# A change to a kernel

A Trainium2 kernel in raw Bass for eight cores. Each change is traced through the code before it is run; then its result is given, and at the end why.

## The reference

~~~python
import jax, jax.numpy as jnp
from jax import lax
import numpy as np
D_MODEL = 1024
BATCH = 1
SEQ = 512
DEPTH = 2
N_A_LAYERS = DEPTH // 2
CONV_WIDTH = 3
PATTERNS = ((128, 1), (512, 4), (2048, 16))
N_GROUPS = len(PATTERNS)
H_G = 8
HEAD_DIM = 64
D_FF = 4 * D_MODEL
EPS = 1e-5
ALIBI_MAX_BIAS = 8.0
NEG_INF = -1e30
kernel_name = 'yoco_shortconv_dilated_attn_trunk'
def rmsnorm(x, g):
    xf = x.astype(jnp.float32)
    y = xf * lax.rsqrt(jnp.mean(xf * xf, axis=-1, keepdims=True) + EPS)
    return (y * g.astype(jnp.float32)).astype(x.dtype)
def short_conv_mixer(h, w_in, conv_w, w_out):
    S = h.shape[1]
    b, c, u = jnp.split(h @ w_in, 3, axis=-1)
    up = jnp.pad(c * u, ((0, 0), (CONV_WIDTH - 1, 0), (0, 0)))
    conv = sum(conv_w[k] * up[:, CONV_WIDTH - 1 - k: CONV_WIDTH - 1 - k + S] for k in range(CONV_WIDTH))
    return (b * conv) @ w_out
def padded_len(S, window):
    return -(-S // window) * window
def to_blocks(t, dilation, blk, seq_pad):
    B, S = t.shape[:2]
    t = jnp.pad(t, [(0, 0), (0, seq_pad - S)] + [(0, 0)] * (t.ndim - 2))
    return t.reshape(B, seq_pad // (dilation * blk), blk, dilation, *t.shape[2:])
def kv_context(tb):
    prev = jnp.pad(tb, [(0, 0), (1, 0)] + [(0, 0)] * 4)[:, :-1]
    return jnp.concatenate([prev, tb], axis=2)
def dilated_branch(q, k_ctx, v_ctx, window, dilation, slopes):
    B, S, H, dh = q.shape
    blk = window // dilation
    seq_pad = padded_len(S, window)
    qb = to_blocks(q, dilation, blk, seq_pad)
    nb = qb.shape[1]
    s = jnp.einsum('bnqrhd,bnkrhd->bnrhqk', qb, k_ctx).astype(jnp.float32) * (dh ** -0.5)
    a = jnp.arange(blk)[:, None]
    c = jnp.arange(2 * blk)[None, :]
    j = blk + a - c
    n = jnp.arange(nb)[:, None, None]
    valid = (j >= 0) & (j <= blk) & ((n > 0) | (c >= blk))
    bias = -slopes[:, None, None] * (dilation * j).astype(jnp.float32)
    s = jnp.where(valid[None, :, None, None], s + bias, NEG_INF)
    lse = jax.nn.logsumexp(s, axis=-1)
    p = jnp.exp(s - lse[..., None]).astype(v_ctx.dtype)
    o = jnp.einsum('bnrhqk,bnkrhd->bnqrhd', p, v_ctx).reshape(B, seq_pad, H, dh)[:, :S]
    lse = jnp.transpose(lse, (0, 1, 4, 2, 3)).reshape(B, seq_pad, H)[:, :S]
    return o, lse
def setup_inputs(seed: int = 0) -> dict:
    key = jax.random.key(seed)
    ks = jax.random.split(key, 14)
    n_a = N_A_LAYERS
    n_b = DEPTH - N_A_LAYERS
    qw = N_GROUPS * H_G * HEAD_DIM
    f32 = jnp.float32
    nrm = lambda k, shape: jax.random.normal(k, shape, f32)
    return {
        'x': nrm(ks[0], (BATCH, SEQ, D_MODEL)),
        'norm_mix': 1.0 + 0.05 * nrm(ks[1], (DEPTH, D_MODEL)),
        'norm_mlp': 1.0 + 0.05 * nrm(ks[2], (DEPTH, D_MODEL)),
        'w_a_in': nrm(ks[3], (n_a, D_MODEL, 3 * D_MODEL)) * D_MODEL ** -0.5,
        'conv_w': nrm(ks[4], (n_a, CONV_WIDTH, D_MODEL)) * CONV_WIDTH ** -0.5,
        'w_a_out': nrm(ks[5], (n_a, D_MODEL, D_MODEL)) * D_MODEL ** -0.5,
        'norm_kv': 1.0 + 0.05 * nrm(ks[6], (D_MODEL,)),
        'w_kv': nrm(ks[7], (D_MODEL, 2 * qw)) * D_MODEL ** -0.5,
        'w_q': nrm(ks[8], (n_b, D_MODEL, qw)) * D_MODEL ** -0.5,
        'w_o': nrm(ks[9], (n_b, H_G * HEAD_DIM, D_MODEL)) * (H_G * HEAD_DIM) ** -0.5,
        'w_up': nrm(ks[10], (DEPTH, D_MODEL, D_FF)) * D_MODEL ** -0.5,
        'w_down': nrm(ks[11], (DEPTH, D_FF, D_MODEL)) * (0.5 * D_FF ** -0.5),
        'norm_final': 1.0 + 0.05 * nrm(ks[12], (D_MODEL,)),
    }
def reference(x, norm_mix, norm_mlp, w_a_in, conv_w, w_a_out, norm_kv, w_kv, w_q, w_o, w_up, w_down, norm_final):
    B, S, _ = x.shape
    slopes = 2.0 ** (-ALIBI_MAX_BIAS * jnp.arange(1, H_G + 1, dtype=jnp.float32) / H_G)
    h = x
    shared = []
    for l in range(DEPTH):
        if l < N_A_LAYERS:
            h = h + short_conv_mixer(rmsnorm(h, norm_mix[l]), w_a_in[l], conv_w[l], w_a_out[l])
        else:
            if l == N_A_LAYERS:
                kv = (rmsnorm(h, norm_kv) @ w_kv).reshape(B, S, N_GROUPS, 2, H_G, HEAD_DIM)
                for g, (window, dil) in enumerate(PATTERNS):
                    blk = window // dil
                    sp = padded_len(S, window)
                    shared.append((kv_context(to_blocks(kv[:, :, g, 0], dil, blk, sp)),
                                   kv_context(to_blocks(kv[:, :, g, 1], dil, blk, sp))))
            i = l - N_A_LAYERS
            q = (rmsnorm(h, norm_mix[l]) @ w_q[i]).reshape(B, S, N_GROUPS, H_G, HEAD_DIM)
            outs, lses = [], []
            for g, (window, dil) in enumerate(PATTERNS):
                o_g, lse_g = dilated_branch(q[:, :, g], shared[g][0], shared[g][1], window, dil, slopes)
                outs.append(o_g.astype(jnp.float32))
                lses.append(lse_g)
            wts = jax.nn.softmax(jnp.stack(lses), axis=0)
            o = jnp.sum(wts[..., None] * jnp.stack(outs), axis=0).astype(h.dtype)
            h = h + o.reshape(B, S, H_G * HEAD_DIM) @ w_o[i]
        hn = rmsnorm(h, norm_mlp[l])
        h = h + jnp.square(jax.nn.relu(hn @ w_up[l])) @ w_down[l]
    return rmsnorm(h, norm_final)
_drawn_inputs = setup_inputs
def setup_inputs(seed=0):
    import zlib
    import numpy as np
    out = dict(_drawn_inputs(seed))
    spreads = {}
    factors = {'norm_kv': 4.213}
    for name, (base, spread) in spreads.items():
        noise = np.random.default_rng([zlib.crc32(name.encode()), seed]).standard_normal(out[name].shape)
        drawn = base * np.exp(spread * noise) if base else spread * noise
        out[name] = __import__('jax').numpy.asarray(drawn.astype(out[name].dtype))
    for name, factor in factors.items():
        out[name] = (out[name] * factor).astype(out[name].dtype)
    return out
~~~

## The kernel

This version passes the check below. Parts that the changes do not touch are left out, as marked.

~~~python
from contextlib import ExitStack
import concourse.bass as bass
from concourse import mybir
F32 = mybir.dt.float32
F32R = mybir.dt.float32r
ALU = mybir.AluOpType
ACT = mybir.ActivationFunctionType
AX = mybir.AxisListType
P = 128
SEQ = 512
D = 1024
KC = D // P
FF = 4 * D
FC = FF // P
N_GROUPS, H_G, HEAD = 3, 8, 64
WIDTH = H_G * HEAD
PAIRS = H_G // 2
DILATIONS = (1, 4, 16)
CLASSES = 4
# ... lines 20 to 27 left out
STRIP = WINDOW // CLASSES
PITCH = (COLS + 15) // 16 * 16
ZONE = 2 * STRIP
# ... lines 31 to 33 left out
FAR_KEYS = FAR + ZONE
SCORES = 2 * FAR_KEYS + NEAR_KEYS
SCORES0 = (2 * FAR_KEYS, 0, FAR_KEYS)
BLOCKS = SCORES // P
PANEL = KC * P
RAW_RING = 12
LOOK = 4
HI_RING = LOOK + 2
HALF = PANEL // 2
# ... lines 43 to 52 left out
N_V = N_GROUPS * TILE_PANELS
WO0 = V_P0 + N_V
# ... lines 55 to 58 left out
H_PLACES, XQ_PLACES = KC * COLS // PANEL, 2 * KC * ZONE // PANEL
# ... lines 60 to 67 left out
BANKS = 4
U_IN = 0
# ... lines 70 to 74 left out
U_V = U_K + N_K
U_PV = U_V + 2 * N_GROUPS
U_UP1 = U_PV + PAIRS
U_DOWN1 = U_UP1 + UP1_TILES
EARLY, FIRST_BANKS = 4, 6
WARM_UP = 12
AHEAD = EARLY + HI_RING
MIX0, GMLP0, GKV, MIX1, GMLP1 = (n * KC for n in range(5))
# ... lines 83 to 86 left out
N_CONST = SHARED + HALO
STAT_WIDTHS = (COLS, MAIN)
# ... lines 89 to 96 left out
P_RING = 4
# ... lines 98 to 100 left out
Z_RING = 3
FIRST_SCORES, PAIR_EVERY, TURN_AFTER = N_GROUPS, 5, 3
def scores_at(t):
    pair, rest = divmod(t - FIRST_SCORES, PAIR_EVERY)
    return pair if rest == 0 and 0 <= pair < PAIRS else None
def turn_at(t):
    pair, rest = divmod(t - FIRST_SCORES, PAIR_EVERY)
# ... lines 108 to 112 left out
        place = free.pop(0)
# ... lines 114 to 117 left out
class Steps:
    def __init__(self):
        self.n = 0
    def add(self):
        self.n += 1
        return 1
def yoco_core(nc, x_t, weights, consts, dist, gain_final, ident, out_q):
    ctx = ExitStack()
    with ctx:
        base = (nc.sbuf_base + 63) // 64 * 64
        ctx.enter_context(nc.sbuf_tensor("slab", [P, (nc.sbuf_usable_end - base - 128) // 4], F32))
        end = nc.sbuf_usable_end - 64
        def place(name, shape, dt, offset):
            size = 4
            for n in shape:
                size *= n
            after = offset + (size + 31) // 32 * 32
            assert after <= end, (name, after - end)
            return nc.alloc_sbuf_tensor_at(name, [P, *shape], dtype=dt, offset=offset), after
        h, at = place("h", [KC, COLS], F32, base)
# ... lines 138 to 141 left out
        xn_hi_rows, at = place("xn_hi", [KC, PITCH], F32R, at)
# ... lines 143 to 145 left out
        z_hi, at = place("z_hi", [FC, MAIN], F32R, z_area)
# ... lines 147 to 149 left out
        w_raw, _ = place("w_raw", [RAW_RING, PANEL], F32, ring_area)
        w_lo, at = place("w_lo", [RAW_RING, PANEL], F32R, ring_area)
        w_hi, at = place("w_hi", [HI_RING, PANEL], F32R, at)
        rstd, at = place("rstd", [COLS], F32, at)
        rstd2, at = place("rstd2", [COLS], F32, at)
        sq_sum, at = place("sq_sum", [COLS], F32, at)
        sq, at = place("sq", [COLS], F32, at)
        tmp, at = place("tmp", [2, MAIN], F32, at)
        tmp2, at = place("tmp2", [COLS], F32, at)
        cst, at = place("cst", [N_CONST], F32, at)
        ones, at = place("ones", [P], F32, at)
        idn, at = place("idn", [P], F32, at)
        ms, at = place("ms", [STAT_COLS], F32, at)
        roots, at = place("roots", [STAT_COLS], F32, at)
        ms1, at = place("ms1", [1], F32, at)
        root1, at = place("root1", [1], F32, at)
        rstd1_sq, at = place("rstd1_sq", [1], F32, at)
        ss1, at = place("ss1", [3], F32, at)
        ss_final, at = place("ss_final", [2], F32, at)
        ms_first, at = place("ms_first", [1], F32, at)
        ss_head, at = place("ss_head", [H_G], F32, at)
        rec, at = place("rec", [H_G], F32, at)
        mx, at = place("mx", [H_G], F32, at)
        negm, at = place("negm", [H_G], F32, at)
# ... lines 174 to 176 left out
        cu, at = place("cu", [LAGS + HALO * FAR], F32, scratch)
        conv, at = place("conv", [3, MAIN], F32, at)
        gate, at = place("gate", [MAIN], F32, at)
        mixed, at = place("mixed", [MAIN], F32, at)
        assert at <= z_end
        xkv, at = place("xkv", [KC, 2, MAIN], F32R, x_area)
        xkv_hi, xkv_lo = (xkv[:, :, n, :] for n in range(2))
        xq_area = at
        xq_hi, at = place("xq_hi", [KC, ZONE], F32R, at)
        xq_lo, at = place("xq_lo", [KC, ZONE], F32R, at)
        xq_raw, _ = place("xq_raw", [XQ_PLACES, PANEL], F32, xq_area)
        xq_w_lo, after_xq = place("xq_w_lo", [XQ_PLACES, PANEL], F32R, xq_area)
        assert max(at, after_xq) <= x_end
# ... lines 190 to 195 stand in the diff
        o_hi, at = place("o_hi", [PAIRS, ZONE], F32R, at)
        o_lo, at = place("o_lo", [PAIRS, ZONE], F32R, at)
        dist_area = at
        far_dist, at = place("far_dist", [SCORES], F32, at)
        h_q, at = place("h_q", [KC, ZONE], F32, at)
        strip_area = at
        third_strip, at = place("third_strip", [KC, 2, STRIP], F32R, at)
        strip_part, at = place("strip_part", [WIDTH], F32, at)
        key_part, at = place("key_part", [2, FAR_KEYS], F32, at)
        assert at <= z_end
        xn1_hi, at = place("xn1_hi", [KC, ZONE], F32R, x_area)
        xn1_lo, at = place("xn1_lo", [KC, ZONE], F32R, at)
        assert at <= xq_area
        z1_hi, at = place("z1_hi", [FC, ZONE], F32R, z_area)
        z1_lo, at = place("z1_lo", [FC, ZONE], F32R, at)
        relu1, at = place("relu1", [2, HALF], F32, at)
        zz, at = place("zz", [Z_RING, HALF], F32, at)
        h2, at = place("h2", [D], F32, at)
        h2_gained, at = place("h2_gained", [D], F32, at)
        h2_sq, at = place("h2_sq", [D], F32, at)
        final, at = place("final", [D], F32, at)
        assert at <= dist_area
        h1_t, at = place("h1_t", [D], F32, dist_area)
        assert at <= strip_area
        gfin, at = place("gfin", [D], F32, strip_area)
        assert at <= z_end
        score_banks = ctx.enter_context(nc.psum_tensor("score_banks", [P, 2 * HALF], F32))
        turn_banks = ctx.enter_context(nc.psum_tensor("turn_banks", [P, 2 * HALF], F32))
        banks = [ctx.enter_context(nc.psum_tensor(f"bank{n}", [P, HALF], F32)) for n in range(BANKS)]
        stat = turn_banks[:, HALF:]
        def sem(name):
            return ctx.enter_context(nc.semaphore(name))
        half_ready = [sem(f"half_ready{n}") for n in range(EARLY)]
        half_hi, half_lo = sem("half_hi"), sem("half_lo")
        raw_ready = [sem(f"raw_ready{n}") for n in range(PLACES)]
        x_ready = [sem(f"x_ready{n}") for n in range(KC)]
        cst_ready, idn_ready, dist_ready, gfin_ready = (sem(n) for n in ("cst_ready", "idn_ready", "dist_ready",
                                                                         "gfin_ready"))
        ones_ready = sem("ones_ready")
        hi_done, lo_done, panel_done = sem("hi_done"), sem("lo_done"), sem("panel_done")
        act_freed, dve_freed = sem("act_freed"), sem("dve_freed")
        xhi_done, xn_ready = sem("xhi_done"), sem("xn_ready")
        zhi_done, z_ready = sem("zhi_done"), sem("z_ready")
        xkvhi_done, xkv_ready, xqhi_done, xq_ready = (sem(n) for n in ("xkvhi_done", "xkv_ready", "xqhi_done",
                                                                       "xq_ready"))
        mixed_ready, h_ready = sem("mixed_ready"), sem("h_ready")
        sq_step, sq_ready = sem("sq_step"), sem("sq_ready")
        x_squared = sem("x_squared")
        ss_done, std_done, inv_ready, inv_spread = (sem(n) for n in ("ss_done", "std_done", "inv_ready", "inv_spread"))
        rstd_taken = sem("rstd_taken")
# ... lines 246 to 251 stand in the diff
        exp_done, rec_ready = sem("exp_done"), sem("rec_ready")
        pv_done, ohi_done, o_ready = sem("pv_done"), sem("ohi_done"), sem("o_ready")
        wo_half, h1a_ready, h1b_ready, h1_turned = sem("wo_half"), sem("h1a_ready"), sem("h1b_ready"), sem("h1_turned")
        xn1hi_done, xn1hi_act, xn1_ready = sem("xn1hi_done"), sem("xn1hi_act"), sem("xn1_ready")
        ss1_done, ss1_ready, std1_done, inv1_ready = (sem(n) for n in ("ss1_done", "ss1_ready", "std1_done",
                                                                       "inv1_ready"))
        zz_ready, zt_done, z1hi_done, z1_ready = sem("zz_ready"), sem("zt_done"), sem("z1hi_done"), sem("z1_ready")
        down_half = sem("down_half")
        h2_ready, h2_squared, msf_ready, stdf_done = (sem(n) for n in ("h2_ready", "h2_squared", "msf_ready",
                                                                       "stdf_done"))
        h2g_ready, invf_ready = sem("h2g_ready"), sem("invf_ready")
        out_ready, out_done = sem("out_ready"), sem("out_done")
        def freed(u):
            by_act = [(U_UP0, U_DOWN0), (U_PV - 2, U_PV), (U_UP1, U_DOWN1)]
            count = sum(max(0, min(u + 1, end) - begin) for begin, end in by_act)
            if any(begin <= u < end for begin, end in by_act):
                return act_freed, count
            return dve_freed, u + 1 - count
        def bank(u):
            n = u % FIRST_BANKS
            if u < U_OUT and n < 2:
                return score_banks[:, n * HALF:(n + 1) * HALF]
            return banks[(n if u < U_OUT else u) % BANKS]
        def held(u):
            if u < U_OUT:
                return u - FIRST_BANKS
            if u < U_OUT + BANKS:
                return max(t for t in range(U_OUT) if t % FIRST_BANKS >= 2 and t % FIRST_BANKS % BANKS == u % BANKS)
            return u - BANKS
# ... lines 281 to 289 left out
        def landed(p):
            place, _, uses = places[p]
# ... lines 292 to 296 left out
        def other_tile(first):
            return STAT_TILES.index(P + Q0 - first)
# ... lines 299 to 310 left out
        def _(sp):
            def load(p):
                place, before, _ = places[p]
# ... lines 314 to 323 left out
            def load_half(p, half, ready):
                cols = slice(half * HALF, (half + 1) * HALF)
# ... lines 326 to 345 left out
        def _(pe):
            def weights_still(p, out, hi, lo, chunks, cols, first=True, last=True, hi_ready=None, ready=None, ready0=0,
                              w0=0):
                for n, k in enumerate(chunks):
# ... lines 350 to 357 left out
                    mm = pe.matmul(out, w_hi[:, hi_slot(p), w], lo[:, k, cols], start=False, stop=ends)
# ... lines 359 to 372 left out
            def sorted_sums_of_squares():
                pe.wait_ge(sq_ready, 3)
                pe.wait_ge(rstd_taken, 2)
                for col, t in enumerate(STAT_TILES):
                    mm = pe.matmul(stat[:, col:col + 1], sq[:, t:t + P], ones[:, 0:1], start=col == 0,
                                   stop=col == STAT_COLS - 1, skip_group_check=True)
                mm.then_inc(ss_done, 1)
            def spread():
                pe.wait_ge(inv_ready, 1)
                for col in SPREAD_TILES:
                    t = STAT_TILES[col]
                    mm = pe.matmul(stat[:, t:t + P], roots[:, col:col + 1].broadcast_to([P, P]), idn[:, :],
# ... lines 385 to 392 left out
            for k in range(KC):
# ... lines 394 to 403 left out
                for n in range(EARLY):
                    p, w, width = early(k, n)
                    mm = pe.matmul(bank(U_IN + n)[:, 0:width], panel_lo(p)[:, w], xn_hi[:, k, 0:width], start=False,
# ... lines 407 to 417 left out
            for j in range(KC):
# ... lines 419 to 421 left out
                weights_still(p, bank(u)[:, 0:MAIN], z_hi, z_lo, range(KC), slice(0, MAIN),
                              hi_ready=zhi_done if j == 0 else None,
                              ready=z_ready if j == 0 else None).then_inc(panel_done, 1)
# ... lines 425 to 433 left out
            for j in range(KC):
                u = U_DOWN0 + j
                pe.wait_ge(*freed(u - BANKS))
                for q in range(FC // KC):
                    p = DOWN0 + j * (FC // KC) + q
                    pe.wait_ge(lo_done, p + 1)
                    weights_still(p, bank(u)[:, 0:MAIN], z_hi, z_lo, range(q * KC, (q + 1) * KC), slice(0, MAIN),
                                  first=q == 0, last=q == FC // KC - 1, hi_ready=zhi_done if j == 0 else None,
                                  ready=z_ready if j == 0 else None,
                                  ready0=KC).then_inc(panel_done, 1)
            def turn_queries(g):
# ... lines 445 to 449 left out
                for pair in range(PAIRS):
                    cols = slice(pair * P, (pair + 1) * P)
                    mm = pe.transpose(turn_banks[:, halves[g % 2]][:, cols], q_tok[:, g % 2, cols], idn[:, :])
                mm.then_inc(q_turned, 1)
            pe.wait_ge(idn_ready, 16)
            for t in range(N_Q):
# ... lines 456 to 460 left out
                for c in range(2):
# ... lines 462 to 464 left out
                    mm = tokens_still(p, bank(u)[:, :], xq_hi[:, k, :], xq_lo[:, k, :], halves[c], first=k == 0,
                                      last=k == KC - 1)
# ... lines 467 to 472 left out
            def scores(pair):
# ... lines 474 to 481 left out
                for g, first, end in ((1, 0, FAR_KEYS), (2, FAR_KEYS, near), (0, near, HALF), (0, HALF, SCORES)):
                    for e, out in enumerate((score_banks, turn_banks)):
                        heads = slice(e * HEAD, (e + 1) * HEAD)
                        mm = pe.matmul(out[:, first:end], q_t[heads, pair, g, :], k_t[heads, pair, first:end],
                                       start=True, stop=True)
                mm.then_inc(s_done, 1)
            def turn_probs(n):
# ... lines 489 to 492 left out
                for b in range(BLOCKS):
                    mm = pe.transpose(turn_banks[:, b * P:(b + 1) * P], prob[:, n % P_RING, b * P:(b + 1) * P],
# ... lines 495 to 501 left out
            for t in range(N_K):
                p, u, g = K_P0 + t, U_K + t, t % N_GROUPS
                first, keys = (NEAR0, NEAR_KEYS) if g == 0 else (0, FAR_KEYS)
                pe.wait_ge(lo_done, p + 1)
                pe.wait_ge(*freed(u - BANKS))
                if g == 0:
                    weights_still(p, bank(u)[:, 0:keys], xkv_hi, xkv_lo, range(KC), slice(first, first + keys),
                                  hi_ready=xkvhi_done if t == 0 else None,
                                  ready=xkv_ready if t == 0 else None).then_inc(panel_done, 1)
                else:
                    both = bank(u)[:, 0:2 * keys].rearrange("p (a b) -> p a b", a=2)
                    for k in range(KC):
                        w = slice(k * P, (k + 1) * P)
                        pe.matmul(both, w_hi[:, hi_slot(p), w], xkv[:, k, :, 0:keys], start=k == 0, stop=False,
                                  skip_group_check=True)
                        mm = pe.matmul(bank(u)[:, 0:keys], panel_lo(p)[:, w], xkv_hi[:, k, 0:keys], start=False,
                                       stop=k == KC - 1, skip_group_check=True)
                    mm.then_inc(panel_done, 1)
# ... lines 520 to 523 left out
            for t in range(N_V):
                p, (g, q) = V_P0 + t, divmod(t, TILE_PANELS)
                pe.wait_ge(lo_done, p + 1)
                for part, (first, _, _) in enumerate(V_TILES[g]):
                    u, tokens = U_V + 2 * g + part, slice(first, first + P)
                    if q == 0:
                        pe.wait_ge(*freed(u - BANKS))
                    if (g, part) in V_STRIPS:
                        if q == 0:
                            pe.wait_ge(strip_ready, 2)
                        for c in range(2):
                            k = 2 * q + c
                            both = third_strip[:, k, :, :].rearrange("p a b -> p (a b)")
                            pe.matmul(bank(u)[:, :], both, w_hi[:, hi_slot(p), halves[c]], start=k == 0, stop=False)
                            mm = pe.matmul(bank(u)[:, :], both, panel_lo(p)[:, halves[c]], start=False,
                                           stop=k == KC - 1)
                        continue
                    for c in range(2):
                        k = 2 * q + c
                        mm = tokens_still(p, bank(u)[:, :], xkv_hi[:, k, tokens], xkv_lo[:, k, tokens], halves[c],
# ... lines 544 to 582 stand in the diff
            project(2, 0)
            project(3, 0).then_inc(wo_half, 1)
            project(1, 1).then_inc(panel_done, 1)
            project(2, 1).then_inc(panel_done, 1)
            pe.wait_ge(t_used, H_G)
            turn_h1(0)
            project(3, 1).then_inc(panel_done, 1)
            def turn_z(n):
                pe.wait_ge(zz_ready, n + 1)
                if n < 2:
                    pe.wait_ge(xn1_ready, (n + 1) * (KC // 2))
                else:
                    pe.wait_ge(z1_ready, n - 1)
                for i in range(HALF // P):
                    c = n % 2 * HALF + i * P
                    mm = pe.transpose(turn_banks[:, c:c + P], zz[:, n % Z_RING, i * P:(i + 1) * P], idn[:, :])
                mm.then_inc(zt_done, 1)
            for n in range(UP1_TILES):
                u = U_UP1 + n
                pe.wait_ge(*freed(u - BANKS))
                for q in range(TILE_PANELS):
                    p = UP1 + n * TILE_PANELS + q
                    pe.wait_ge(lo_done, p + 1)
                    for c in range(2):
                        k = 2 * q + c
                        if n == 0 and k < KC // 2:
                            pe.wait_ge(xn1hi_done, k + 1)
                        elif n == 0:
                            pe.wait_ge(xn1hi_act, k - KC // 2 + 1)
                        mm = tokens_still(p, bank(u)[:, :], xn1_hi[:, k, :], xn1_lo[:, k, :], halves[c], first=k == 0,
                                          last=k == KC - 1, lo_ready=(xn1_ready, k + 1) if n == 0 else None)
                    mm.then_inc(panel_done, 1)
                    if n == 0 and q == 0:
                        turn_h1(1)
                if n and n % 2 == 0:
                    turn_z(n - 2)
                    turn_z(n - 1)
            for part in range(2):
                pe.wait_ge(*freed(U_DOWN1 + part - BANKS))
            def down(k, part):
                pe.wait_ge(lo_done, DOWN1 + k + 1)
                pe.wait_ge(z1_ready, k // (HALF // P) + 1)
                return tokens_still(DOWN1 + k, bank(U_DOWN1 + part)[:, :], z1_hi[:, k, :], z1_lo[:, k, :], halves[part],
                                    first=k == 0, last=k == FC - 1)
            for k in range(FC - SPLIT_END):
                down(k, 0)
                down(k, 1).then_inc(panel_done, 1)
# ... lines 630 to 632 left out
            for k in range(FC - SPLIT_END, FC):
                mm = down(k, 0)
            mm.then_inc(down_half, 1)
            for k in range(FC - SPLIT_END, FC):
                down(k, 1).then_inc(panel_done, 1)
        @block.scalar
        def _(act):
            def hi_part(p):
                if p < N_PANELS:
                    act.wait_ge(*landed(p))
                    if p >= HI_RING:
                        act.wait_ge(panel_done, p - HI_RING + 1)
                    act.copy(w_hi[:, hi_slot(p), :], panel_raw(p)).then_inc(hi_done, 1)
            def gained(out, in_, gain, j):
                return act.activation(out, in_, ACT.Copy, scale=cst[:, gain + j:gain + j + 1])
            def root(n, to, width):
                act.wait_ge(ss_done, n + 1)
                act.activation(to[:, 0:width], stat[:, 0:width], ACT.Sqrt, scale=1.0 / D,
                               bias=cst[:, EPSC:EPSC + 1]).then_inc(std_done, 1)
# ... lines 652 to 658 left out
            def first_hi(p, half, ready, done):
                cols = slice(half * HALF, (half + 1) * HALF)
# ... lines 661 to 720 left out
            def copy_keys(t):
# ... lines 722 to 725 left out
                act.copy(key_part[:, n % 2, :], bank(U_K + t)[:, FAR_KEYS:2 * FAR_KEYS]).then_inc(key_copied, 1)
            def copy_queries(g):
                act.wait_ge(q_turned, g + 1)
                half = g % 2 * HALF
                turned = turn_banks[:, half:half + HALF].rearrange("p (a q) -> p a q", q=ZONE)
                act.copy(q_t[:, :, g, :], turned).then_inc(qt_ready, 1)
# ... lines 732 to 740 left out
            for t in range(N_K + N_V):
# ... lines 742 to 752 left out
                if t >= N_K and (t - N_K) % TILE_PANELS == TILE_PANELS - 1:
                    g = (t - N_K) // TILE_PANELS
                    act.wait_ge(panel_done, K_P0 + t + 1)
                    for part, (first, rows, b) in enumerate(V_TILES[g]):
                        u, col = U_V + 2 * g + part, STAT_TILES.index(first)
                        if (g, part) in V_STRIPS:
                            other, col = other_half(rows), other_tile(first)
                            act.activation(strip_part[rows, :], bank(u)[other, :], ACT.Copy,
                                           scale=roots[other, col:col + 1]).then_inc(strip_shifted, 1)
                        elif g == N_GROUPS - 1:
                            act.activation(v_sb[rows, b, :], bank(u)[rows, :], ACT.Copy,
                                           scale=roots[rows, col:col + 1]).then_inc(act_freed, 1)
# ... lines 765 to 781 stand in the diff
            def z1_hi_part(n):
                act.wait_ge(zt_done, n + 1)
                c = HALF // P
                act.copy(z1_hi[:, n * c:(n + 1) * c, :].rearrange("p a b -> p (a b)"),
                         turn_banks[:, n % 2 * HALF:(n % 2 + 1) * HALF]).then_inc(z1hi_done, 1)
            for n in range(UP1_TILES):
                u = U_UP1 + n
                for q in range(TILE_PANELS):
                    p = UP1 + n * TILE_PANELS + q
                    if q == TILE_PANELS - 1:
                        act.wait_ge(panel_done, p + 1)
# ... lines 793 to 799 left out
            for k in range(FC):
# ... lines 801 to 804 left out
                if k in SQUARES1_AT:
                    part = SQUARES1_AT.index(k)
                    cols = slice(part * HALF, (part + 1) * HALF)
                    act.wait_ge((h1a_ready, h1b_ready)[part], 1)
                    act.activation(h2_sq[:, cols], h1_t[:, cols], ACT.Square,
                                   accum_out=ss1[:, part:part + 1]).then_inc(ss1_done, 1)
                if k == ROOT1_AT:
                    act.wait_ge(ss1_ready, 1)
                    act.activation(root1[:, :], ss1[:, 2:3], ACT.Sqrt, scale=1.0 / D,
                                   bias=cst[:, EPSC:EPSC + 1]).then_inc(std1_done, 1)
            for part in range(2):
                cols = slice(part * HALF, (part + 1) * HALF)
                act.wait_ge(h2_ready, part + 1)
                act.activation(h2_sq[:, cols], h2[:, cols], ACT.Square,
# ... lines 819 to 821 left out
            act.activation(root1[:, :], ss_final[:, 1:2], ACT.Sqrt, scale=1.0 / D,
                           bias=ms_first[:, 0:1]).then_inc(stdf_done, 1)
        @block.vector
        def _(dve):
# ... lines 826 to 850 left out
            def inverse_rms(n):
                cols = slice(0, STAT_WIDTHS[n])
# ... lines 853 to 866 left out
            def first_lo(p, half, hi_ready, done):
                cols = slice(half * HALF, (half + 1) * HALF)
# ... lines 869 to 890 left out
            for n in range(3 * KC):
# ... lines 892 to 901 left out
                elif part == 1:
                    times, ready = sums, dve_freed
                    if j == 0:
# ... lines 905 to 911 left out
                        times, ready = rstd2, dve_step
# ... lines 913 to 1019 left out
            for t in range(N_K + N_V):
                if t < N_K:
# ... lines 1022 to 1024 left out
                    if g == 0:
                        dve.tensor_tensor(to[:, 0:NEAR_KEYS], sums[:, 0:NEAR_KEYS], rstd[:, NEAR0:NEAR0 + NEAR_KEYS],
                                          ALU.mult).then_inc(dve_freed, 1)
                    else:
# ... lines 1029 to 1031 left out
                        dve.tensor_tensor(part, sums[:, 0:FAR_KEYS], part, ALU.add).then_inc(dve_freed, 1)
                        dve.wait_ge(*freed(u))
                        ends = (0, FAR_KEYS) if g == 1 else (0, P, FAR_KEYS)
                        for begin, end in reversed(tuple(zip(ends, ends[1:]))):
                            ins = dve.tensor_tensor(to[:, 0:end - begin], part[:, begin:end], rstd[:, begin:end],
                                                    ALU.mult)
# ... lines 1038 to 1043 left out
                if t >= N_K and (t - N_K) % TILE_PANELS == TILE_PANELS - 1:
                    g = (t - N_K) // TILE_PANELS
                    for part, (first, rows, b) in enumerate(V_TILES[g]):
                        u, col = U_V + 2 * g + part, STAT_TILES.index(first)
                        if (g, part) in V_STRIPS:
                            dve.wait_ge(strip_shifted, V_STRIPS.index((g, part)) + 1)
                            dve.scalar_tensor_tensor(out=v_sb[rows, b, :], in0=bank(u)[rows, :],
                                                     scalar=roots[rows, col:col + 1], in1=strip_part[rows, :],
                                                     op0=ALU.mult, op1=ALU.add).then_inc(dve_freed, 1)
                        elif g < N_GROUPS - 1:
                            dve.wait_ge(panel_done, K_P0 + t + 1)
                            dve.tensor_scalar(v_sb[rows, b, :], bank(u)[rows, :], roots[rows, col:col + 1], None,
                                              ALU.mult).then_inc(dve_freed, 1)
                if scores_at(t) is not None:
                    for e in range(2):
                        invert_sums(2 * scores_at(t) + e)
            for pair in range(PAIRS):
                dve.wait_ge(ohi_done, pair + 1)
                dve.tensor_tensor(o_lo[:, pair, :], bank(U_PV + pair)[:, 0:ZONE],
                                  o_hi[:, pair, :].bitcast(F32), ALU.subtract).then_inc(o_ready, 1)
                dve.wait_ge(o_ready, pair + 1)
# ... lines 1065 to 1070 stand in the diff
                    lo_part(UP1 + 3)
                dve.wait_ge(h1_turned, j // (KC // 2) + 1)
                turned = turn_banks[:, j * P:(j + 1) * P]
                if j < KC // 2:
                    dve.tensor_scalar(xn1_hi[:, j, :], turned, cst[:, GMLP1 + j:GMLP1 + j + 1], None,
                                      ALU.mult).then_inc(xn1hi_done, 1)
                    dve.wait_ge(xn1hi_done, j + 1)
                else:
                    dve.wait_ge(xn1hi_act, KC // 2)
                gained_lo(xn1_lo[:, j, :], turned, GMLP1, j, xn1_hi[:, j, :]).then_inc(xn1_ready, 1)
            def z1_lo_part(n):
                c = HALF // P
                dve.wait_ge(z1hi_done, n + 1)
                dve.tensor_tensor(z1_lo[:, n * c:(n + 1) * c, :].rearrange("p a b -> p (a b)"),
                                  turn_banks[:, n % 2 * HALF:(n % 2 + 1) * HALF],
                                  z1_hi[:, n * c:(n + 1) * c, :].rearrange("p a b -> p (a b)").bitcast(F32),
                                  ALU.subtract).then_inc(z1_ready, 1)
            for n in range(UP1_TILES):
                u = U_UP1 + n
                for q in range(TILE_PANELS):
                    if q == TILE_PANELS - 1:
                        dve.wait_ge(*freed(u))
                        if n >= Z_RING:
                            dve.wait_ge(zt_done, n - Z_RING + 1)
                        dve.tensor_tensor(zz[:, n % Z_RING, :], relu1[:, n % 2, :], relu1[:, n % 2, :],
                                          ALU.mult).then_inc(zz_ready, 1)
# ... lines 1097 to 1100 left out
            for k in range(FC):
# ... lines 1102 to 1105 left out
                if k == ROOT1_AT:
                    dve.wait_ge(ss1_done, 2)
                    dve.tensor_tensor(ss1[:, 2:3], ss1[:, 0:1], ss1[:, 1:2], ALU.add).then_inc(ss1_ready, 1)
                if k == FC - LOOK:
# ... lines 1110 to 1113 left out
                    step(dve.tensor_tensor(rstd1_sq[:, :], root1[:, :], root1[:, :], ALU.mult))
            for part in range(2):
                cols, u = slice(part * HALF, (part + 1) * HALF), U_DOWN1 + part
                if part == 0:
                    dve.wait_ge(down_half, 1)
                else:
                    dve.wait_ge(panel_done, N_PANELS)
                dve.scalar_tensor_tensor(out=h2[:, cols], in0=bank(u)[:, :], scalar=rstd1_sq[:, 0:1],
# ... lines 1122 to 1132 left out
            for cols in OUT_PIECES:
                dve.wait_ge(h2g_ready, 1 if cols.stop <= HALF else 2)
                dve.tensor_scalar(final[:, cols], h2_gained[:, cols], root1[:, 0:1], ms1[:, 0:1], ALU.mult,
                                  ALU.mult).then_inc(out_ready, 1)
        @block.gpsimd
        def _(pool):
            pool.memset(ones[:, :], 1.0).then_inc(ones_ready, 1)
            steps = Steps()
            def squares(width, chunks, ready):
                for k in range(chunks):
                    pool.wait_ge(*ready(k))
# ... lines 1144 to 1146 left out
                    ins = pool.tensor_tensor(to[:, 0:width], h[:, k, 0:width], h[:, k, 0:width], ALU.mult)
                    if k:
                        ins.then_inc(sq_step, steps.add())
                        pool.wait_ge(sq_step, steps.n)
                        ins = pool.tensor_tensor(sq_sum[:, 0:width], sq_sum[:, 0:width], sq[:, 0:width], ALU.add)
                    if k < chunks - 1:
                        ins.then_inc(sq_step, steps.add())
                return ins
            pool.wait_ge(ss_done, 1)
            squares(MAIN, KC, lambda k: freed(U_OUT + k)).then_inc(sq_ready, 1)
            pool.wait_ge(ss_done, 2)
            squares(MAIN, KC, lambda k: (h_ready, k + 1)).then_inc(sq_step, steps.add())
            pool.wait_ge(sq_step, steps.n)
            window = sq_sum[:, 0:WINDOW]
            pool.tensor_copy(sq[:, 0:FAR], sq_sum[:, WINDOW:MAIN]).then_inc(sq_step, steps.add())
            pool.tensor_copy(in_strips(sq[:, Q0:Q0 + ZONE]), first_classes(window)).then_inc(sq_step, steps.add())
            pool.tensor_copy(in_twos(sq[:, Q0 + ZONE:MAIN]), other_classes(window)).then_inc(sq_step, steps.add())
            pool.wait_ge(sq_step, steps.n)
            pool.sem_inc(sq_ready, 1)
            pool.wait_ge(panel_done, K_P0)
            for j in range(KC):
                pool.tensor_copy(in_strips(h_q[:, j, :]), first_classes(h[:, j, 0:WINDOW])).then_inc(hq_ready, 1)
# ... lines 1169 to 1174 stand in the diff
                pool.wait_ge(h2_ready, part + 1)
                pool.tensor_tensor(h2_gained[:, cols], h2[:, cols], gfin[:, cols], ALU.mult).then_inc(h2g_ready, 1)
def build(nc, arrays):
    ins = {n: nc.dram_tensor(n, a.shape, F32, kind="ExternalInput").ap() for n, a in arrays.items()}
    out_q = nc.dram_tensor("out_q", (ZONE, D), F32, kind="ExternalOutput").ap()
    yoco_core(nc, ins["x_t"], ins["weights"], ins["consts"], ins["dist"], ins["gain_final"], ins["ident"], out_q)
def core_columns(core):
    start, far, _, _ = core_tokens(core)
# ... lines 1183 to 1201 left out
def kernel(x, norm_mix, norm_mlp, w_a_in, conv_w, w_a_out, norm_kv, w_kv, w_q, w_o, w_up, w_down, norm_final):
# ... lines 1203 to 1209 left out
    def blocks(w, row, col, rows=D, width=P):
# ... lines 1211 to 1220 left out
    for pair in range(PAIRS):
# ... lines 1222 to 1230 left out
    first = weights[:EARLY].reshape(EARLY, P, KC, P).transpose(1, 2, 0, 3)
# ... lines 1232 to 1240 left out
    for core in range(N_CORES):
        start, far, _, _ = core_tokens(core)
# ... lines 1243 to 1269 left out
    for core in range(N_CORES):
        start, _, (begin, end), classes = core_tokens(core)
        for strip, c in enumerate(classes):
            tokens = slice(begin + c, end, CLASSES)
            first = strip * STRIP + (begin + c - start - strip) // CLASSES
            out[0, tokens] = r.results[core]["out_q"][first:first + (end - begin) // CLASSES]
    return out
~~~

## The check

Each version is built for the chip and then run in the instruction-level simulator with its race detector on. The run must end, and the outputs must be finite and agree with the reference within bounds. A version can fail by a data race, a semaphore race, a deadlock, NaN or inf, wrong values, a read of memory that it has not written, or a refusal by the build. The simulator fills memory that was never written with NaN and refuses most reads of bytes that still belong to an earlier tile.

## Change 1, to the kernel above

~~~diff
--- before.py
+++ after.py
@@ -190,6 +190,7 @@
         k_t, at = place("k_t", [PAIRS, SCORES], F32, z_area)
         q_tok, at = place("q_tok", [2, WIDTH], F32, at)
         q_t, at = place("q_t", [PAIRS, N_GROUPS, ZONE], F32, at)
+        h_res, _ = place("h_res", [D], F32, at)
         prob, at = place("prob", [P_RING, SCORES], F32, at)
         prob_t, at = place("prob_t", [H_G, SCORES], F32, at)
         v_sb, at = place("v_sb", [BLOCKS, WIDTH], F32, at)
@@ -246,6 +247,7 @@
         dve_step = sem("dve_step")
         s_done, s_used, mx_ready, p_ready = sem("s_done"), sem("s_used"), sem("mx_ready"), sem("p_ready")
         t_done, t_used = sem("t_done"), sem("t_used")
+        hq_turned, res_ready = sem("hq_turned"), sem("res_ready")
         hq_ready, strip_ready, strip_shifted = sem("hq_ready"), sem("strip_ready"), sem("strip_shifted")
         q_ready, q_turned, qt_ready = sem("q_ready"), sem("q_turned"), sem("qt_ready")
         key_copied, key_added = sem("key_copied"), sem("key_added")
@@ -544,39 +546,48 @@
                                           first=k == 0, last=k == KC - 1)
                 mm.then_inc(panel_done, 1)
                 attention_steps(N_K + t)
-            pe.wait_ge(s_used, H_G)
-            for j in range(KC):
-                if j == 0:
-                    pe.wait_ge(hq_ready, KC)
-                pe.matmul(score_banks[:, j * P:(j + 1) * P], h_q[:, j, :], idn[:, :],
-                          start=j % (KC // 2) == 0, stop=False, skip_group_check=True)
-            def attend(pair):
+            def turn_residual():
+                pe.wait_ge(s_used, H_G)
+                pe.wait_ge(hq_ready, KC)
+                for j in range(KC):
+                    mm = pe.transpose(score_banks[:, j * P:(j + 1) * P], h_q[:, j, :], idn[:, :])
+                mm.then_inc(hq_turned, 1)
+            def attend(pair, blocks):
                 u = U_PV + pair
-                pe.wait_ge(*freed(u - BANKS))
+                if 0 in blocks:
+                    pe.wait_ge(*freed(u - BANKS))
+                    pe.wait_ge(t_used, 2 * pair + 2)
                 if pair == 0:
-                    pe.wait_ge(*freed(U_PV - 1))
-                    pe.wait_ge(*freed(U_PV - 3))
-                pe.wait_ge(t_used, 2 * pair + 2)
-                for b in range(BLOCKS):
+                    pe.wait_ge(*freed(U_PV - 3 if 0 in blocks else U_PV - 1))
+                for b in blocks:
                     for e in range(2):
                         n = 2 * pair + e
                         mm = pe.matmul(bank(u)[e * HEAD:(e + 1) * HEAD, 0:ZONE], v_sb[:, b, n * HEAD:(n + 1) * HEAD],
                                        prob_t[:, n, b * P:(b + 1) * P], start=b == 0, stop=b == BLOCKS - 1)
-                mm.then_inc(pv_done, 1)
+                if b == BLOCKS - 1:
+                    mm.then_inc(pv_done, 1)
             def project(pair, part):
                 p = WO0 + pair
                 if part == 0:
                     pe.wait_ge(o_ready, pair + 1)
                     pe.wait_ge(lo_done, p + 1)
+                if pair == 0 and part == 0:
+                    pe.wait_ge(res_ready, 1)
                 return tokens_still(p, score_banks[:, halves[part]], o_hi[:, pair, :], o_lo[:, pair, :], halves[part],
-                                    first=False, last=pair == PAIRS - 1, skip_group_check=True)
+                                    first=pair == 0, last=pair == PAIRS - 1)
             def turn_h1(part):
                 pe.wait_ge((h1a_ready, h1b_ready)[part], 1)
                 for j in range(part * (KC // 2), (part + 1) * (KC // 2)):
                     mm = pe.transpose(turn_banks[:, j * P:(j + 1) * P], h1_t[:, j * P:(j + 1) * P], idn[:, :])
                 mm.then_inc(h1_turned, 1)
-            for pair in range(PAIRS):
-                attend(pair)
+            far_blocks, near_blocks = range(BLOCKS - 2), range(BLOCKS - 2, BLOCKS)
+            attend(0, far_blocks)
+            attend(1, far_blocks)
+            turn_residual()
+            attend(0, near_blocks)
+            attend(1, near_blocks)
+            attend(2, range(BLOCKS))
+            attend(3, range(BLOCKS))
             project(0, 0)
             project(0, 1).then_inc(panel_done, 1)
             project(1, 0)
@@ -765,17 +776,15 @@
                 if scores_at(t) is not None:
                     for e in range(2):
                         exponentials(2 * scores_at(t) + e)
+            act.wait_ge(hq_turned, 1)
+            act.copy(h_res[:, :], score_banks[:, :]).then_inc(res_ready, 1)
             for pair in range(PAIRS):
                 act.wait_ge(pv_done, pair + 1)
                 act.copy(o_hi[:, pair, :], bank(U_PV + pair)[:, 0:ZONE]).then_inc(ohi_done, 1)
                 if pair < 2:
                     hi_part(UP1 + pair)
             hi_part(UP1 + 2)
-            act.wait_ge(wo_half, 1)
-            act.copy(h1_t[:, 0:HALF], score_banks[:, 0:HALF]).then_inc(h1a_ready, 1)
             hi_part(UP1 + 3)
-            act.wait_ge(panel_done, WO0 + PAIRS)
-            act.copy(h1_t[:, HALF:], score_banks[:, HALF:]).then_inc(h1b_ready, 1)
             act.wait_ge(h1_turned, 2)
             for j in range(KC // 2, KC):
                 gained(xn1_hi[:, j, :], turn_banks[:, j * P:(j + 1) * P], GMLP1, j).then_inc(xn1hi_act, 1)
@@ -1065,6 +1074,9 @@
                 dve.sem_inc(dve_freed, 1)
                 if pair < 2:
                     lo_part(UP1 + pair)
+            dve.wait_ge(res_ready, 1)
+            dve.wait_ge(wo_half, 1)
+            dve.tensor_tensor(h1_t[:, 0:HALF], score_banks[:, 0:HALF], h_res[:, 0:HALF], ALU.add).then_inc(h1a_ready, 1)
             lo_part(UP1 + 2)
             for j in range(KC):
                 if j == KC // 2:
@@ -1169,6 +1181,9 @@
             pool.wait_ge(xkv_ready, KC)
             for n, part in enumerate((xkv_hi, xkv_lo)):
                 pool.tensor_copy(third_strip[:, :, n, :], part[:, :, P:P + STRIP].bitcast(F32)).then_inc(strip_ready, 1)
+            pool.wait_ge(res_ready, 1)
+            pool.wait_ge(panel_done, WO0 + PAIRS)
+            pool.sem_inc(h1b_ready, 1)
             pool.wait_ge(gfin_ready, 16)
             for part in range(2):
                 cols = slice(part * HALF, (part + 1) * HALF)
~~~

### Trace

1. Hunks in order.
- `h_res` `[D]` F32 is placed at the offset where `prob` then begins; `at` does not advance.
- Semaphores `hq_turned`, `res_ready` are added.
- PE: the identity matmuls of `h_q` into `score_banks` become `turn_residual()` (transposes, `hq_turned`). `attend` takes a block list. `project` waits `res_ready` once and starts with `first=pair == 0`. The call order is rewritten.
- ACT: copies `score_banks` to `h_res` (`res_ready`). Both `act.copy` into `h1_t` go, with their waits on `wo_half` and `panel_done`.
- DVE: an add into `h1_t[:, 0:HALF]`, incrementing `h1a_ready`.
- Pool: waits `res_ready` and `panel_done >= WO0 + PAIRS`, then `sem_inc(h1b_ready, 1)`.

2. Placement of `h_res`. It covers 1024 floats from the start of `prob`, so slot 0 and part of slot 1 of the ring. Could a late probability transpose still read them? The writer is `act.copy(h_res[:, :], score_banks[:, :])` behind `act.wait_ge(hq_turned, 1)`. `hq_turned` rides on the last transpose of `turn_residual`, which PE issues after `attention_steps(N_K + t)` for every t. The tensor engine page of the Trainium skill says matmuls start and complete in program order, so all earlier `prob` transposes on PE have ended. By `scores_at` the pairs fall at t = 3, 8, 13, 18, and turning follows by `TURN_AFTER = 3`; the last trip is t = 23. The body of `attention_steps` is left out. ACT's exponentials precede the copy on ACT, and the PE transposes depended on them. No conflict is visible. Size: `prob` behind it is larger than `D` floats (four rows of more than 512), so nothing after it is touched.

3. `turn_residual`. It waits `s_used >= H_G` (scores consumed) and `hq_ready >= KC` (8 pool copies). Eight 128-column fp32 transposes fill two banks, j = 0..3 in the first and 4..7 in the second. Orientation: `h_q[:, j, :]` is [128 channels, ZONE tokens], and the old matmul with `idn` moving gave the same transpose. ACT reads both banks after `hq_turned`. PE's next write there is `project(0, 0)` with `start=True`; is the copy finished by then? `if pair == 0 and part == 0: pe.wait_ge(res_ready, 1)` stands before it. `project(0, 1)` follows on the same queue. `first=pair == 0` starts each bank afresh, and pair 3 ends it; the residual is no longer in PSUM, so somebody must add it for both halves.

4. `attend` split. For pair 0 the far blocks wait `freed(U_PV - BANKS)`, `t_used >= 2` and `freed(U_PV - 3)`; the near blocks wait `freed(U_PV - 1)`. Question: do the far blocks hold values written by ACT for V index 2, whose two tiles are U_PV-2 and U_PV-1? `SCORES0 = (2 * FAR_KEYS, 0, FAR_KEYS)` puts pattern 0 (near) in the last blocks. If V index equalled pattern index, far blocks would be read too early. `V_TILES` and the host order of V panels are left out. Evidence: `by_act` counts both of V index 2's tiles as ACT's, whereas a tile in `V_STRIPS` increments `dve_freed`. So index 2 has no strip. The strips come from `P:P + STRIP` of the far keys, so they fit indices 0 and 1 being the far groups and index 2 the near one.

5. Under that reading `freed(U_PV - 3)` covers every DVE-written V tile for the far blocks, and `freed(U_PV - 1)` the ACT tiles for the near blocks. Pair 1 far waits `freed(U_PV + 1 - BANKS)`, the same count, and `t_used >= 4`. Pairs 2 and 3 wait on tiles in the ACT range and come after the near wait. `pv_done` is incremented only where b is the last block, so once for each pair, in order 0, 1, 2, 3. Open accumulations of pairs 0 and 1 lie in different banks, and e = 0, 1 lie in different quadrants. A reversed V order cannot be excluded from printed lines, but it is the less consistent reading.

6. Deadlock check. ACT waits `hq_turned` before its `o_hi` copies; PE reaches `turn_residual` after far blocks that need only V and `t_used` work, which stands earlier on ACT and DVE. DVE waits `wo_half` after all four `o_ready` and before `lo_part(UP1 + 2)`; PE's projections up to pair 3 part 0 need `o_ready` and `lo_done` of the WO panels, both earlier. PE's `turn_h1(0)` needs `h1a_ready`, then `project(3, 1)` gives `panel_done` = WO0 + PAIRS, on which the pool's increment waits. `turn_h1(1)` waits `h1b_ready`. No cycle.

7. The DVE add. `in0` is PSUM, `in1` SBUF, output SBUF F32: one PSUM input, legal by the PSUM page. Waits: `res_ready` for `h_res`, `wo_half` for bank 0 of `score_banks`. PE is meanwhile writing the other bank through `project(1, 1)` and later. That closes the collision question.

8. `h1_t[:, HALF:]`. Who writes it? The old line `act.copy(h1_t[:, HALF:], score_banks[:, HALF:]).then_inc(h1b_ready, 1)` is removed. The DVE hunk writes `0:HALF` only. The printed context runs from the add through `lo_part(UP1 + 2)`, `for j in range(KC)`, `if j == KC // 2:` and `lo_part(UP1 + 3)` with no second add. The pool hunk has two waits and a bare `pool.sem_inc(h1b_ready, 1)`; GpSimd could not read `score_banks` anyway. So nothing printed puts projection plus residual into columns 512..1023.

9. Consequence. `turn_h1(1)` passes its wait and transposes `h1_t[:, j * P:(j + 1) * P]` for j = 4..7. `h1_t` sits at `dist_area`, over `far_dist` and then `h_q`. More than 512 floats of `far_dist` were loaded, and the pool wrote all of `h_q`, so columns 512..1023 hold distances and residual values in another layout: written, finite bytes. Would the simulator refuse them as another tile's? If fixed raw placements that alias on purpose are not refused, only never-written NaN would show, and these bytes were written. Ordering: PE waited `hq_ready`, and `far_dist` was consumed before the probabilities, so no unordered access appears.

10. The garbage reaches `xn1_hi/lo` chunks 4..7, the sum of squares over `h1_t[:, HALF:]`, and the residual in `h2`. Half the hidden channels are wrong by order one, in every token; squares stay non-negative, so the roots stay finite.

11. Weighing. Step 8 is certain on every schedule and gives finite wrong output. Step 4's possible race depends on unseen `V_TILES` and looks consistent. A refusal of aliased bytes is the next alternative. The forecast is wrong values.

Verdict before the run: it gives wrong values (chance of passing: 3 in 100).

### Result

The version produced NaN or inf.

~~~text
NonfiniteError: turn_banks has 32585 nonfinite elements, 49.72076416015625%
~~~

## Trying a fix

Step 8 found it: nothing writes `h1_t[:, HALF:]`. The stale `far_dist` tail likely holds huge masked distances. Relu and squaring would overflow roughly half of one 128 by 512 `zz` tile, and 32585 of 65536 is the message's 49.72% in `turn_banks`.

~~~diff
--- before.py
+++ after.py
@@ -1081,4 +1081,6 @@
             for j in range(KC):
                 if j == KC // 2:
+                    dve.wait_ge(panel_done, WO0 + PAIRS)
+                    dve.tensor_tensor(h1_t[:, HALF:], score_banks[:, HALF:], h_res[:, HALF:], ALU.add).then_inc(h1b_ready, 1)
                     lo_part(UP1 + 3)
                 dve.wait_ge(h1_turned, j // (KC // 2) + 1)
@@ -1182,7 +1184,4 @@
             for n, part in enumerate((xkv_hi, xkv_lo)):
                 pool.tensor_copy(third_strip[:, :, n, :], part[:, :, P:P + STRIP].bitcast(F32)).then_inc(strip_ready, 1)
-            pool.wait_ge(res_ready, 1)
-            pool.wait_ge(panel_done, WO0 + PAIRS)
-            pool.sem_inc(h1b_ready, 1)
             pool.wait_ge(gfin_ready, 16)
             for part in range(2):
~~~

VectorE now writes the second half and signals `h1b_ready` itself, so its count stays one. The add follows `project(3, 1)` and precedes the wait for `h1_turned` at two, which `turn_h1(1)` supplies, so no cycle appears. `h_res` is intact until `z1_lo` is written later on VectorE. The remaining risk is the order of V tiles in the left-out `V_TILES`, or a race that the nonfinite stop hid. Chance of passing: 87 in 100.

The patched version passed the check.

The run confirms that one VectorE add for columns 512..1023, in place of the bare pool increment, removes the nonfinite values; the patched version was not run on a chip. It does not measure the stale distances: their size is a guess at left-out data, and so is the reading that the stopped read was of a `zz` tile. The patch cures the fault, keeps `turn_residual` and the split `attend`, and gives up only the pool's signal. The two hunks were run together only.

## Why change 1 failed

A semaphore count writes no data: `h1b_ready` may rise only behind the instruction that fills the bytes its waiters read. That comes from the code. Before the change the rule held because the increment rode on `act.copy(h1_t[:, HALF:], score_banks[:, HALF:]).then_inc(h1b_ready, 1)`, and `score_banks` already held projection plus residual. A chip would be harmed too, since by the code of the failing version no engine computes those columns (not run).

The trace in hindsight. Step 8 found the missing writer and is right; the consequence went wrong in steps 9 and 10. Step 9 called the stale bytes "written, finite bytes" and asked nothing about their size. Its "only never-written NaN would show" leaves out overflow. Step 10 said "wrong by order one" and "the roots stay finite", and step 11 repeats the slip with "gives finite wrong output".

The stale part of `far_dist` is the end of the near group, by `(0, HALF, SCORES)`, and a mask has to be far larger than order one to switch off a key; the fill itself is not printed. Two squarings follow: `dve.tensor_tensor(zz[:, n % Z_RING, :], relu1[:, n % 2, :], relu1[:, n % 2, :],` and ACT's `ACT.Square` over `h1_t`. The scale `rstd1_sq` comes after both, so a value near 1e30 becomes inf, and the sum of squares is at risk as well. Following the magnitude through those lines would have pointed to non-finite values.

Step 4's possible early read of V tiles is not a fault shown by any run: the patched version keeps the `attend` order of the change and passed.

To carry over. When a removed write leaves a buffer holding an earlier alias, ask how large those bytes can be, mask constants above all. Then carry that size through every square before the normalisation, before choosing between wrong values and inf.
